# A change to a kernel

A Trainium2 kernel in Tile. Each change is traced through the code before it is run; then its result is given, and at the end why.

## The inputs

From the reference program:

~~~python
D_MODEL = 1024
BATCH = 1
SEQ = 1024
DEPTH = 2
GRID_W = 64
CTX_LEN = 256
EPS = 1e-6
F_GROUPS = 4
F_GROUP_DIM = D_MODEL // 16
F_WIDTH = F_GROUPS * F_GROUP_DIM
M_HEADS = 4
M_HEAD_DIM = 3 * D_MODEL // 32
M_WIDTH = M_HEADS * M_HEAD_DIM
M_CHUNK = 64
K_CONV = 5
A_HEADS = 4
A_NOPE = 64
A_ROPE = 32
A_V = 3 * D_MODEL // 32
A_WIDTH = A_HEADS * A_V
Q_LORA = D_MODEL // 4
KV_LORA = D_MODEL // 8
Q_BLOCK = 128
ROPE_THETA = 10000.0
MLP_HIDDEN = 4 * D_MODEL
IN_WIDTHS = (F_WIDTH, M_WIDTH, M_WIDTH, M_WIDTH, M_WIDTH, 4 * M_HEADS, Q_LORA, KV_LORA, A_ROPE)
IN_WIDTH = F_WIDTH + 4 * M_WIDTH + 4 * M_HEADS + Q_LORA + KV_LORA + A_ROPE
MIX_WIDTH = F_WIDTH + M_WIDTH + A_WIDTH
kernel_name = "hybrid_fourier_mlstm_mla_dit_block"
_drawn_inputs = setup_inputs
def setup_inputs(seed: int = 0) -> dict:
    key = jax.random.key(seed)
    ks = jax.random.split(key, 24)
    nrm = lambda k, shape, s: jax.random.normal(k, shape, jnp.float32) * s
    gain = lambda k, shape: 1.0 + 0.02 * jax.random.normal(k, shape, jnp.float32)
    f_bias = jnp.linspace(3.0, 6.0, M_HEADS, dtype=jnp.float32)
    z = jnp.zeros((M_HEADS,), jnp.float32)
    gate_base = jnp.concatenate([z, f_bias, z, f_bias])
    return {
        "x": nrm(ks[0], (BATCH, SEQ, D_MODEL), 1.0),
        "c": nrm(ks[1], (BATCH, D_MODEL), 1.0),
        "ctx": nrm(ks[2], (BATCH, CTX_LEN, D_MODEL), 1.0),
        "c_ctx": nrm(ks[3], (D_MODEL,), 1.0),
        "w_mod": nrm(ks[4], (DEPTH, D_MODEL, 6 * D_MODEL), 0.5 * D_MODEL ** -0.5),
        "b_mod": nrm(ks[5], (DEPTH, 6 * D_MODEL), 0.01),
        "g_norm1": gain(ks[6], (DEPTH, D_MODEL)),
        "g_norm2": gain(ks[7], (DEPTH, D_MODEL)),
        "w_in": nrm(ks[8], (DEPTH, D_MODEL, IN_WIDTH), D_MODEL ** -0.5),
        "b_gates": gate_base[None, :] + nrm(ks[9], (DEPTH, 4 * M_HEADS), 0.1),
        "conv_qk": nrm(ks[10], (DEPTH, K_CONV, 2 * M_WIDTH), K_CONV ** -0.5),
        "g_mlstm": gain(ks[11], (DEPTH, M_WIDTH)),
        "g_q_norm": gain(ks[12], (DEPTH, Q_LORA)),
        "g_kv_norm": gain(ks[13], (DEPTH, KV_LORA)),
        "w_uq": nrm(ks[14], (DEPTH, Q_LORA, A_HEADS * (A_NOPE + A_ROPE)), Q_LORA ** -0.5),
        "w_ukv": nrm(ks[15], (DEPTH, KV_LORA, A_HEADS * (A_NOPE + A_V)), KV_LORA ** -0.5),
        "w_out": nrm(ks[16], (DEPTH, MIX_WIDTH, D_MODEL), MIX_WIDTH ** -0.5),
        "w_up": nrm(ks[17], (DEPTH, D_MODEL, MLP_HIDDEN), D_MODEL ** -0.5),
        "w_down": nrm(ks[18], (DEPTH, MLP_HIDDEN, D_MODEL), MLP_HIDDEN ** -0.5),
        "g_final": gain(ks[19], (D_MODEL,)),
    }
def setup_inputs(seed=0):
    import zlib
    import numpy as np
    out = dict(_drawn_inputs(seed))
    spreads = {}
    factors = {'ctx': 3.681,
     'g_norm1': 8.0,
     'g_norm2': 4.488,
     'g_mlstm': 8.0,
     'g_q_norm': 8.0,
     'g_kv_norm': 8.0,
     'g_final': 2.858}
    for name, (base, spread) in spreads.items():
        noise = np.random.default_rng([zlib.crc32(name.encode()), seed]).standard_normal(out[name].shape)
        drawn = base * np.exp(spread * noise) if base else spread * noise
        out[name] = __import__('jax').numpy.asarray(drawn.astype(out[name].dtype))
    for name, factor in factors.items():
        out[name] = (out[name] * factor).astype(out[name].dtype)
    return out
~~~

## The kernel

This version passes the check below. Parts that the changes do not touch are left out, as marked.

~~~python
import concourse.bass as bass
import concourse.tile as tile
from concourse import mybir
F32 = mybir.dt.float32
F32R = mybir.dt.float32r
I32 = mybir.dt.int32
AF = mybir.ActivationFunctionType
ALU = mybir.AluOpType
AX = mybir.AxisListType
PSUM = bass.MemoryType.PSUM
D = 1024
NL = 1024
NCX = 256
NT = NL + NCX
EPS = 1e-6
HID = 4096
BLK = [(0, 512, 0), (512, 512, 0), (1024, 256, 1)]
V_C, V_BM, V_G1, V_G2, V_GF, V_CV, V_GM, V_GQ, V_GK, V_BG = 0, 16, 112, 128, 144, 152, 212, 218, 222, 224
NV = 226
# ... lines 20 to 22 left out
def build(tc, A, out, dbg=None):
    nc = tc.nc
    uid = [0]
    def nm(s):
        uid[0] += 1
        return f"{s}_{uid[0]}"
    seen, alias = {}, {}
    def T(pool, shape, dt=F32, tag=None, **kw):
        tag = alias.get(tag, tag)
        kw = seen.setdefault((id(pool), tag), kw)
        return pool.tile(list(shape), dt, tag=tag, name=nm(tag), **kw)
    keep = []
    class Pools:
        def __init__(self):
            self.l = []
        def __call__(self, name, bufs=1, side="left", space=None):
            kw = dict(name=nm(name), bufs=bufs, reuse_waits="tile")
            if space is not None:
                kw["space"] = space
            else:
                kw["side"] = side
            cm = tc.tile_pool(**kw)
            p = cm.__enter__()
            keep.append(p)
            self.l.append(cm)
            return p
        def close(self):
            for cm in reversed(self.l):
                cm.__exit__(None, None, None)
            self.l = []
    V, S, G, PE = nc.vector, nc.scalar, nc.gpsimd, nc.tensor
    def f32(ap):
        return ap.bitcast(F32)
    dram = Pools()
    dp = dram("dram", space=bass.MemoryType.DRAM)
    def DT(name, shape):
        return T(dp, shape, F32, tag=name)
    cpool = Pools()
    cst = cpool("const")
    ident = T(cst, [128, 128], tag="cst")
    nc.sync.dma_start(ident, A["cst"][:, :128])
    vec = T(cst, [128, NV], tag="vec")
# ... lines 65 to 67 left out
    modT = [T(cst, [128, 2, 48], tag=f"mod{l}") for l in range(2)]
    Gm = [[T(cst, [128, 2, 8], tag=f"G{l}{i}") for i in range(2)] for l in range(2)]
    gmh = T(cst, [128, 6], tag="gmh")
    V.tensor_scalar(gmh, vec[:, V_GM:V_GM + 6], 0.5, None, ALU.mult)
    cs = T(cst, [128, 8, 32], tag="cs")
    kcol = T(cst, [128, 4], tag="kcol")
    V.memset(kcol[:, 1:2], 2.282174203884313)
    def mm3(ps, lh, ll, rh, rl, first, last):
        PE.matmul(ps, lh, rh, start=first, stop=False)
        PE.matmul(ps, lh, rl, start=False, stop=False)
        PE.matmul(ps, ll, rh, start=False, stop=last)
# ... lines 79 to 89 stand in the diff
        V.tensor_scalar(hv, v, -0.5, None, ALU.mult)
        V.tensor_scalar(y.bitcast(I32), v.bitcast(I32), -0.5, 1597463007.0, ALU.mult, ALU.add)
        t = T(pool, [128, 16], tag="rs_t")[:rows, :n]
        for _ in range(3):
            V.tensor_tensor(t, y, y, ALU.mult)
            V.tensor_tensor(t, t, hv, ALU.mult)
            V.scalar_tensor_tensor(y, t, 1.5, y, ALU.add, ALU.mult)
    def rstd_bcast(ss, n, width, pool, psp, tag):
# ... lines 98 to 106 left out
        pb = T(psp, [128, 512], tag=tag)
        for t in range(nt):
            sl = slice(t * 128, (t + 1) * 128)
# ... lines 110 to 112 left out
    xs = [DT(f"xs{b}", [128, 8, BLK[b][1]]) for b in range(3)]
    dq = DT("dq", [384, NT])
    dk = DT("dk", [384, NT])
    dv = DT("dv", [NT, 768])
    du = DT("du", [256, NT])
    dg_ = DT("dgt", [16, NT])
    dA = DT("dA", [104, 1])
    dB = DT("dB", [104, 1])
    dmb = DT("dmb", [80, 1])
    dnu = DT("dnu", [80, 1])
    ddc = DT("ddc", [1, 80])
    dM = DT("dM", [104, 128])
# ... lines 125 to 147 stand in the diff
            sc = modT[l][:, w, 8 + 24 * i:16 + 24 * i]
            V.scalar_tensor_tensor(Gm[l][i][:, w], sc, 1.0, vec[:, (V_G1, V_G2)[i] + 8 * l:(V_G1, V_G2)[i] + 8 * l + 8],
                                   ALU.add, ALU.mult)
    def accum_ss(ss, x, j, pool, n):
        if j == 0:
            S.activation(ss[:, :n], x, AF.Square)
        else:
            sq = T(pool, [128, 512], tag="sq")
            S.activation(sq[:, :n], x, AF.Square)
            G.tensor_tensor(ss[:, :n], ss[:, :n], sq[:, :n], ALU.add)
    def modulate(l, i, b, xt, ss, h, pool, psp, tag):
# ... lines 159 to 177 stand in the diff
    th = T(wk, [128, 16], tag="gth")
    S.activation(th, gt, AF.Tanh)
# ... lines 180 to 190 stand in the diff
                ps = T(psA, [128, 4, 128], tag="tr", bufs=4)
                for i in range(4):
                    k = g * 4 + i
                    PE.transpose(ps[:, i, :], xi[:, k * 128:(k + 1) * 128], ident)
                (S.copy if g else V.tensor_copy)(xT[b][:, g * 4:g * 4 + 4, t * 128:(t + 1) * 128], ps)
# ... lines 196 to 203 stand in the diff
    st.close()
    order = [[8, 9, 0, 1, 2, 3, 4, 5, 6, 7], [9, 8, 7, 6, 5, 4, 3, 2, 1, 0]]
    for l in range(2):
# ... lines 207 to 213 stand in the diff
        aT = T(prep, [128, 104], tag="aT")
        wkT = T(prep, [128, 104], tag="wkT")
# ... lines 216 to 249 stand in the diff
            t0, n, w = BLK[b]
            ps = fm(r0, 0, b)
            gst = T(wk, [16, 512], tag="gst")
# ... lines 253 to 259 stand in the diff
        V.memset(Ft, 0.0)
        for d in range(2):
            for ty, tl in ((0, It), (1, Ft)):
                nc.sync.dma_start(tl[64 * d:64 * d + 40], dg_[(2 * d + ty) * 4:(2 * d + ty) * 4 + 4, :].rearrange("h (c t) -> (h c) t", t=128))
        ab = T(gp, [104, 128], tag="ab")
        S.activation(ab, Ft, AF.Abs)
        S.activation(ab, ab, AF.Exp, scale=-1.0)
        lf = T(gp, [104, 128], tag="lf")
        V.tensor_scalar(lf, ab, 2.0, None, ALU.add)
        V.reciprocal(lf, lf)
        V.tensor_tensor(ab, ab, lf, ALU.mult)
# ... lines 271 to 313 left out
        for d in range(2):
            sl = slice(40 * d, 40 * d + 40)
            nc.sync.dma_start(dmb[sl].rearrange("(h c) o -> h (c o)", h=4), mb[:, d])
            nc.sync.dma_start(dnu[sl].rearrange("(h c) o -> h (c o)", h=4), nU[:, d])
            nc.sync.dma_start(ddc[0, sl].rearrange("(h c) -> h c", h=4), dc[:, d])
        mc = T(gp, [104, 2], tag="mc")
        V.memset(mc, 0.0)
        for d in range(2):
            nc.sync.dma_start(mc[64 * d:64 * d + 40, 0:1], dmb[40 * d:40 * d + 40])
            nc.sync.dma_start(mc[64 * d:64 * d + 40, 1:2], dnu[40 * d:40 * d + 40])
# ... lines 324 to 333 stand in the diff
        for src, dst in ((a_, aT), (wkr, wkT), (cm, flT)):
            ps = T(pst, [128, 512], tag="t")
            PE.transpose(ps[:, :104], src, ident[:104, :104])
            V.tensor_copy(dst, ps[:, :104])
        do_gemv()
        r = unit(1)
        for b in range(3):
            t0, n, w = BLK[b]
            sets = [((0, 1), vec[:, V_GQ + 2 * l:V_GQ + 2 * l + 2], 256), ((3,), vec[:, V_GK + l:V_GK + l + 1], 128)]
            if w == 1 and not ctx_all:
                sets = sets[1:]
            for tiles, g, width in sets:
                s2 = T(wk, [128, 512], tag="s2", bufs=2)
                raw = []
                for j, i in enumerate(tiles):
                    ps = fm(r if i < 2 else r0, i % 2, b)
                    o = T(wk, [128, 512], tag="ev", bufs=2)
                    S.copy(o[:, :n], ps[:, :n])
                    raw.append(o)
                    accum_ss(s2, o[:, :n], j, wk, n)
                R = rstd_bcast(s2, n, width, wk, pst, "t")
                for j, o in enumerate(raw):
                    V.scalar_tensor_tensor(o[:, :n], o[:, :n], g[:, j:j + 1], R[:, :n], ALU.mult, ALU.mult)
                    if width == 256:
# ... lines 358 to 372 stand in the diff
        for ti in range(6):
            if ti % 2 == 0:
                r = unit(3 + ti // 2)
            dst = (dq, dk)[ti // 3]
            cx = ctx_all or ti >= 3
            W = 1286 if cx else 1028
            i = ti % 3
            if True:
                rb = T(wk, [128, 1286], tag="rb")
                G.memset(rb[:, 0:2], 0.0)
                G.memset(rb[:, 1026:1028], 0.0)
                if cx:
                    G.memset(rb[:, 1284:1286], 0.0)
                for b in range(3 if cx else 2):
                    t0, n, w = BLK[b]
# ... lines 388 to 397 left out
                V.scalar_tensor_tensor(ac[:, :W4], rb[:, :W4], 1.0, ac[:, :W4], ALU.add, ALU.mult)
                rows = slice(i * 128, (i + 1) * 128)
# ... lines 400 to 402 left out
            do_gemv()
        for u in range(3):
            r = unit(6 + u)
            for b in range(3 if (ctx_all or u < 2) else 2):
                t0, n, w = BLK[b]
                for t in range(n // 128):
# ... lines 409 to 415 stand in the diff
                    if nv:
                        S.copy(o[:, :nv], ps[:, :nv])
                    if nv < 256:
# ... lines 419 to 430 stand in the diff
        nc.sync.dma_start(msk, A["cst"][:, C_MK:C_MK + 256].rearrange("p (d t) -> p d t", d=2))
        def fourier(atp):
            tb = [T(atp, [128, 2, 4, 512], F32R, tag="tb", bufs=2) for _ in range(2)]
            cc = T(atp, [128, 2, 128], tag="cc")
            nc.sync.dma_start(cc, A["cst"][:, C_CC:C_CC + 256].rearrange("p (d t) -> p d t", d=2))
            for i in range(2):
                for hl in range(2):
                    nc.gpsimd.dma_start(tb[i][:, hl], A["dft"][:, i, hl])
            ar = T(atp, [1, 512], F32R, tag="ar")
            nc.gpsimd.dma_start(ar, A["cst"][0:1, C_AR:C_AR + 512])
            acol = T(atp, [128, 2], F32R, tag="acol")
# ... lines 442 to 447 left out
            for (o, N, scl) in ((0, NL, 1.0), (NL, NCX, 2.0))[:2 if ctx_all else 1]:
# ... lines 449 to 459 left out
                for src, M in ((up, CC), (um, SS)):
# ... lines 461 to 466 left out
                    ucs.append(uc)
                uh = T(atp, [1, 2, 256], F32R, tag="uh")
                ps = T(psS, [128, 512], tag="s")
                for i in range(2):
                    PE.matmul(ps[0:1, i * 128:(i + 1) * 128], uT[:, i, o + H:o + H + 1], CC, start=True, stop=True)
                split((uh[:, 0], uh[:, 1]), ps[0:1, :256], lo=V)
                for i in range(2):
                    sl = slice(i * 128, (i + 1) * 128)
                    pa = T(psS, [128, 512], tag="s")
                    st_ = (slice(None) if N == NL else slice(0, 512, 4))
                    for j in range(nt):
# ... lines 478 to 484 stand in the diff
                    for j in range(nt):
                        for hl in range(2):
                            PE.matmul(pc[:, 0:2], ucs[0][:, hl, j, sl], acol, start=(j + hl == 0), stop=False)
                    for hl in range(2):
                        PE.matmul(pc[:, 0:2], uh[:, hl, sl], acol[0:1, :], start=False, stop=hl == 1)
                    bs = T(atp, [128, 512], tag="bs")
                    S.activation(bs[:, :H], pb[:, :H], AF.Copy, scale=scl)
                    V.scalar_tensor_tensor(yt[:, i, o:o + H], pa[:, :H], scl, bs[:, :H], ALU.mult, ALU.subtract)
                    V.scalar_tensor_tensor(yt[:, i, o + H + 1:o + N][:, ::-1], pa[:, 1:H], scl, bs[:, 1:H], ALU.mult, ALU.add)
                    S.activation(yt[:, i, o + H:o + H + 1], pc[:, 0:1], AF.Copy, scale=scl)
            nc.sync.dma_start(dy[0:256].rearrange("(i p) t -> p i t", p=128)[:, :, :nn], yt[:, :, :nn])
        def tok(ci):
            return slice(ci * 128, (ci + 1) * 128)
# ... lines 498 to 504 left out
        def mlstm():
# ... lines 506 to 508 left out
            for p in range(9):
                for d in range(2):
# ... lines 511 to 517 left out
                    kt = T(mlp_, [128, 384], tag="kt", bufs=2)
# ... lines 519 to 536 left out
            for ci in range(10 if ctx_all else 8):
# ... lines 538 to 550 left out
                for d in range(2):
# ... lines 552 to 569 left out
                    po = T(psL, [128, 512], tag="l")
# ... lines 571 to 595 left out
                pt = T(psL, [128, 512], tag="l")
                for i in range(3):
                    PE.transpose(pt[:, i * 128:(i + 1) * 128], mo[:, i * 128:(i + 1) * 128], ident)
                ym = T(mlp_, [128, 3, 128], tag="ym", bufs=2)
                for i in range(3):
                    S.activation(ym[:, i], pt[:, i * 128:(i + 1) * 128], AF.Copy, scale=gmh[:, 3 * l + i:3 * l + i + 1])
                nc.sync.dma_start(dy[256:640].rearrange("(i p) t -> p i t", p=128)[:, :, tok(ci)], ym)
                yield
        scale = 96.0 ** -0.5
        def attention(atp):
            rope = T(atp, [128, NL], tag="rope")
            nc.sync.dma_start(rope[64:128], A["cst"][64:128, C_RP:C_RP + NL])
# ... lines 608 to 617 stand in the diff
                kr = krw[64:96, tt]
                if w == 0:
                    kr = T(atp, [96, 512], tag="qf", bufs=1)[64:96, :n]
                    t1 = T(atp, [96, 512], tag="q1")
                    V.tensor_tensor(kr, krw[64:96, tt], rope[64:96, tt], ALU.mult)
                    V.tensor_tensor(t1[64:96, :n], krw[96:128, tt], rope[96:128, tt], ALU.mult)
                    V.tensor_tensor(kr, kr, t1[64:96, :n], ALU.add)
                for i in range(2):
# ... lines 626 to 637 stand in the diff
                    tt = slice(t0, t0 + n)
                    ps = T(psS, [128, 512], tag="s")
# ... lines 640 to 646 stand in the diff
                    ps = T(psS, [128, 512], tag="s")
                    for k in range(2):
                        cols = slice(512 * k + 128 * h, 512 * k + 128 * h + 128)
                        mm3(ps[:, :n], wq[:, 0, cols], wq[:, 1, cols], cqn[:, 0, k, tt], cqn[:, 1, k, tt], k == 0, k == 1)
                    qf = T(atp, [96, 512], tag="qf", bufs=1)
                    if w == 0:
                        S.copy(qf[:64, :n], ps[:64, :n])
                        q1 = T(atp, [96, 512], tag="q1")
                        V.tensor_tensor(qf[64:96, :n], ps[64:96, :n], rope[64:96, tt], ALU.mult)
                        V.tensor_tensor(q1[64:96, :n], ps[96:128, :n], rope[96:128, tt], ALU.mult)
# ... lines 657 to 709 stand in the diff
        gens = [attention(mx("at")), mlstm()]
        ga, gm_ = gens
        alive = True
        while alive:
            alive = False
            for g, k in ((ga, 2), (gm_, 1)):
                for _ in range(k):
                    try:
                        next(g)
                        alive = True
                    except StopIteration:
                        pass
# ... lines 722 to 763 stand in the diff
        pst = mp("pst", bufs=2, space=PSUM)
        NG = HID // 256
        ss = [T(xp, [128, BLK[b][1]], tag=f"ss{b}") for b in range(3)]
        def up_block(wu, b):
            n = BLK[b][1]
            res = []
            for g in range(2):
                ps = T(psu, [128, 512], tag="u")
                for k in range(8):
                    mm3(ps[:, :n], wu[g][:, 0, k], wu[g][:, 1, k], h2[b][:, 0, k], h2[b][:, 1, k], k == 0, k == 7)
# ... lines 774 to 780 left out
        def down_block(wd, b, a, g):
            t0, n, w = BLK[b]
            for j in range(8):
                ps = T(psd, [128, 512], tag="d")
                sl = slice(j * 128, (j + 1) * 128)
                for i in range(2):
                    mm3(ps[:, :n], wd[i][:, 0, sl], wd[i][:, 1, sl], a[i][:, 0, :n], a[i][:, 1, :n], i == 0, i == 1)
                V.scalar_tensor_tensor(xT[b][:, j], ps[:, :n], modT[l][:, w, 40 + j:41 + j], xT[b][:, j], ALU.mult, ALU.add)
                if g == NG - 1:
# ... lines 790 to 809 stand in the diff
                    down_block(*pend)
                pend = (wd, b, a, g)
        down_block(*pend)
        if not last:
            hT = [T(bigp, [128, 2, 8, BLK[b][1]], F32R, tag=f"A{b}") for b in range(3)]
            for b in range(3):
                nc.sync.dma_start(xs[b], xT[b])
                modulate(l + 1, 0, b, xT[b], ss[b], hT[b], wk, pst, "t")
            mp.close()
# ... lines 819 to 829 stand in the diff
                    ot = T(wk, [128, 1024], tag="ot", bufs=2)
                    for g in range(2):
                        ps = T(psd, [128, 512], tag="d")
                        for i in range(4):
                            PE.transpose(ps[:, i * 128:(i + 1) * 128], xn[:, g * 4 + i, t * 128:(t + 1) * 128], ident)
                        (S.copy if g else V.tensor_copy)(ot[:, g * 512:(g + 1) * 512], ps)
# ... lines 836 to 842 stand in the diff
    import numpy as np
    g = {k: np.asarray(v) for k, v in inputs.items()}
    f = np.float32
    A = {"xl": np.ascontiguousarray(g["x"][0]), "xc": np.ascontiguousarray(g["ctx"][0]), "w_mod": np.ascontiguousarray(g["w_mod"])}
    kr = np.arange(2192, 2224)
    partner = lambda i: i.reshape(2, 2, 8)[:, ::-1].reshape(-1)
    R = lambda a, b: np.arange(a, b)
    cols = [np.concatenate([R(1792, 1808), np.resize(R(1792, 1808), 48), kr, partner(kr), R(2064, 2192)]), R(1808, 2064)]
    cols += [R(a, a + 256) for a in (0, 256, 512, 768, 1024, 1280, 1536)]
    w = g["w_in"].reshape(2, 8, 128, -1).transpose(0, 2, 1, 3)
# ... lines 853 to 901 left out
    hi = ((t.view(np.uint32) + np.uint32(0x800)) & np.uint32(0xFFFFF000)).view(f)
    t = np.stack([hi, t - hi], 1)
    A["dft"] = np.ascontiguousarray(t.reshape(2, 2, 4, 128, 512).transpose(3, 0, 1, 2, 4))
    return A
def make(A, dbg=None):
    import concourse.bacc as _bacc
    nc = _bacc.Bacc("TRN2", target_bir_lowering=False, num_devices=1)
    aps = {}
    for name, a in A.items():
        aps[name] = nc.dram_tensor(f"in_{name}", a.shape, mybir.dt.from_np(a.dtype), kind="ExternalInput").ap()
    o = nc.dram_tensor("out_0", (1024, 1024), F32, kind="ExternalOutput").ap()
    with tile.TileContext(nc) as tc:
        build(tc, aps, o, dbg)
    return nc
def kernel(**inputs):
    from concourse.bass_utils import run_bass_kernel_spmd
    A = host_arrays(inputs)
    nc = make(A)
    r = run_bass_kernel_spmd(nc, [{f"in_{k}": v for k, v in A.items()}], core_ids=[0])
    return r.results[0]["out_0"].reshape(1, 1024, 1024)
~~~

## The check

Each version is built for the chip and then run in the instruction-level simulator with its race detector on. The run must end, and the outputs must be finite and agree with the reference within bounds. A version can fail by a data race, a semaphore race, a deadlock, NaN or inf, wrong values, a read of memory that it has not written, or a refusal by the build. The simulator fills memory that was never written with NaN and refuses most reads of bytes that still belong to an earlier tile. Tile gives a tile its slot at its first write; tiles of one tag take their slots in the order in which the code first writes them, while other ready work may be reordered; a deadlock over slots is found when the kernel is built. The race detector takes semaphore waits and drains, with what follows from them, as order. Queue order serves between TensorE's matmuls and transposes, except in the row-tile case below; on another engine it does not order a compute instruction's write after an earlier compute instruction's read, whatever the distance. It also counts as data races, when nothing orders them, two engines on one PSUM bank and 32-partition quadrant, reads included; two matmuls from different row tiles of one tiling mode into one bank and quadrant; and two Pool instructions in which different Q7 cores both read or both write the same 16 partitions, the cores being counted from each operand's start partition. A wait on an engine's compute instruction covers its earlier compute instructions. Most reads of SBUF or PSUM bytes last written under another tensor's name are refused, padding included.

## Change 1, to the kernel above

~~~diff
--- before.py
+++ after.py
@@ -79,11 +79,15 @@
     def split(dst, src, hi=None, lo=None):
         (hi or S).activation(dst[0], src, AF.Copy) if (hi is None or hi is S) else hi.tensor_copy(dst[0], src)
         (lo or G).tensor_tensor(dst[1], src, f32(dst[0]), ALU.subtract)
-    def wload(pool, src, n, tag, lo=None):
-        f = T(pool, [128, n], tag=tag + "f")
-        nc.sync.dma_start(f, src)
-        r = T(pool, [128, 2, n], F32R, tag=tag + "r")
-        split((r[:, 0], r[:, 1]), f, lo=lo)
+    ring = None
+    def wunit(src):
+        f = T(ring, [128, 1024], tag="wf", bufs=2)
+        if len(src.shape) == 3:
+            nc.sync.dma_start(f.rearrange("p (k m) -> p k m", k=src.shape[1]), src)
+        else:
+            nc.sync.dma_start(f, src)
+        r = T(ring, [128, 2, 1024], F32R, tag="wr", bufs=6)
+        split((r[:, 0], r[:, 1]), f)
         return r
     def rstd_small(y, v, n, pool, rows=128):
         hv = T(pool, [128, 16], tag="rs_h")[:rows, :n]
@@ -125,23 +129,25 @@
     dW = DT("dW", [104, 128])
     dy = DT("dy", [1024, NT])
     dC = DT("dC", [2, 10, 96, 388])
+    dsm = DT("dsm", [4, 3, 512])
+    drc = DT("drc", [4, 3, 512])
     def gemv_round(l, r, pool, psp, tags):
         ps = T(psp, [128, 512], tag=tags[0])
         for k in range(8):
-            w = T(pool, [128, 1024], tag="gvw")
-            nc.sync.dma_start(w, A["w_mod"][l, k * 128:(k + 1) * 128, r * 1024:(r + 1) * 1024])
+            w = T(ring, [128, 2048], tag="wr")
+            nc.sync.dma_start(w, A["w_mod"][l, k * 128:(k + 1) * 128, r * 2048:(r + 1) * 2048])
             for j in range(4):
-                PE.matmul(ps[32 * j:32 * j + 32, :256], cs[:, k, :], w[:, j * 256:(j + 1) * 256], start=k == 0, stop=k == 7)
-        sb = T(pool, [128, 256], tag="gvs", bufs=1)
-        V.tensor_copy(sb, ps[:, :256])
+                PE.matmul(ps[32 * j:32 * j + 32, :], cs[:, k, :], w[:, j * 512:(j + 1) * 512], start=k == 0, stop=k == 7)
+        sb = T(pool, [128, 512], tag="ev")
+        V.tensor_copy(sb, ps)
         p2 = T(psp, [128, 4, 128], tag=tags[1])
-        for i in range(2):
+        for i in range(4):
             PE.transpose(p2[:, i, :], sb[:, i * 128:(i + 1) * 128], ident)
         for w in range(2):
             V.tensor_tensor(
-                modT[l][:, w, r * 8:(r + 1) * 8].rearrange("p (j i) -> p j i", j=4),
-                p2[:, 0:2, w::32].rearrange("p i j -> p j i"),
-                vec[:, V_BM + 48 * l + 8 * r:V_BM + 48 * l + 8 * r + 8].rearrange("p (j i) -> p j i", j=4),
+                modT[l][:, w, r * 16:(r + 1) * 16].rearrange("p (j i) -> p j i", j=4),
+                p2[:, :, w::32].rearrange("p i j -> p j i"),
+                vec[:, V_BM + 48 * l + 16 * r:V_BM + 48 * l + 16 * r + 16].rearrange("p (j i) -> p j i", j=4),
                 ALU.add)
     def make_G(l, i):
         for w in range(2):
@@ -159,19 +165,24 @@
         n, w = BLK[b][1], BLK[b][2]
         R = rstd_bcast(ss, n, D, pool, psp, tag)
         for k in range(8):
-            t = T(pool, [128, 512], tag="md_t")
-            V.scalar_tensor_tensor(t[:, :n], xt[:, k, :], Gm[l][i][:, w, k:k + 1], R[:, :n], ALU.mult, ALU.mult)
+            t = T(pool, [128, 512], tag="md_t")[:, :n]
+            V.scalar_tensor_tensor(t, xt[:, k, :], Gm[l][i][:, w, k:k + 1], R[:, :n], ALU.mult, ALU.mult)
             sh = modT[l][:, w, 24 * i + k:24 * i + k + 1]
-            S.activation(h[:, 0, k, :], t[:, :n], AF.Identity, bias=sh)
-            V.scalar_tensor_tensor(h[:, 1, k, :], t[:, :n], sh, f32(h[:, 0, k, :]), ALU.add, ALU.subtract)
-    big = Pools()
-    bigp = big("big")
+            if k % 3 == 0:
+                S.activation(h[:, 0, k, :], t, AF.Identity, bias=sh)
+                V.scalar_tensor_tensor(h[:, 1, k, :], t, sh, f32(h[:, 0, k, :]), ALU.add, ALU.subtract)
+            else:
+                S.activation(t, t, AF.Identity, bias=sh)
+                split((h[:, 0, k, :], h[:, 1, k, :]), t)
+    rg = Pools()
+    ring = rg("ring", side="right")
+    bigp = rg("big", side="right")
     hT = [T(bigp, [128, 2, 8, BLK[b][1]], F32R, tag=f"A{b}") for b in range(3)]
     st = Pools()
-    xp = st("xp", side="right")
+    xp = st("xp")
     xT = [T(xp, [128, 8, BLK[b][1]], tag=f"x{b}") for b in range(3)]
     ss = [T(xp, [128, BLK[b][1]], tag=f"ss{b}") for b in range(3)]
-    wk = st("startup", bufs=2, side="right")
+    wk = st("startup", bufs=1)
     psA = st("psA", bufs=2, space=PSUM)
     gt = T(wk, [128, 16], tag="gt")
     V.tensor_scalar(gt, vec[:, V_C:V_C + 16], 0.5, None, ALU.mult)
@@ -180,11 +191,10 @@
     V.memset(cs, 0.0)
     for w in range(2):
         V.scalar_tensor_tensor(cs[:, :, w], th[:, 8 * w:8 * w + 8], 1.0, gt[:, 8 * w:8 * w + 8], ALU.add, ALU.mult)
-    gvp = st("gvp", bufs=8, side="right")
     for b in range(3):
         t0, n, _ = BLK[b]
         for t in range(n // 128):
-            xi = T(wk, [128, 1024], tag="xin", bufs=4)
+            xi = T(wk, [128, 1024], tag="xin", bufs=3)
             src = A["xl"][t0 + t * 128:t0 + t * 128 + 128, :] if b < 2 else A["xc"][t * 128:t * 128 + 128, :]
             nc.sync.dma_start(xi, src)
             for g in range(2):
@@ -196,8 +206,7 @@
         nc.sync.dma_start(xs[b], xT[b])
         for k in range(8):
             accum_ss(ss[b], xT[b][:, k, :], k, wk, n)
-    gemv_round(0, 0, gvp, psA, ("gv", "tr"))
-    gemv_round(0, 1, gvp, psA, ("gv", "tr"))
+    gemv_round(0, 0, wk, psA, ("gv", "tr"))
     make_G(0, 0)
     for b in range(3):
         modulate(0, 0, b, xT[b], ss[b], hT[b], wk, psA, "gv")
@@ -207,7 +216,7 @@
         last = l == 1
         ctx_all = not last
         ap_ = Pools()
-        prep = ap_("prep", side="right")
+        prep = ap_("prep")
         cqn = T(prep, [128, 2, 2, NT], F32R, tag="cqn")
         ckn = T(prep, [128, 2, NT], F32R, tag="ckn")
         krw = T(prep, [128, NT], tag="krw")
@@ -216,34 +225,27 @@
         flT = T(prep, [128, 104], tag="flT")
         decb = T(prep, [96, 80], tag="decb")
         ip = Pools()
-        wp = ip("w", side="right")
-        wk = ip("wk", side="right")
-        gvp = ip("gvp", bufs=2, side="right") if l == 0 else None
+        wk = ip("wk")
         psm = ip("psm", bufs=4, space=PSUM)
         pst = ip("pst", bufs=2, space=PSUM)
-        gv = [(0, 2), (0, 3), (0, 4), (0, 5)] + [(1, i) for i in range(6)] if l == 0 else []
+        gv = [(0, 1), (0, 2), (1, 0), (1, 1), (1, 2)] if l == 0 else []
         def unit(u):
-            r = T(wp, [128, 2, 8, 256], F32R, tag="wr", bufs=2)
-            for q in range(4):
-                f = T(wp, [128, 2, 256], tag="wf", bufs=3)
-                s_ = slice(2 * q, 2 * q + 2)
-                nc.sync.dma_start(f, A["w_in"][l, u, :, s_, :])
-                split((r[:, 0, s_], r[:, 1, s_]), f)
-            return r
+            return [wunit(A["w_in"][l, u, :, 4 * q:4 * q + 4, :]).rearrange("p l (k m) -> p l k m", k=4) for q in range(2)]
         def fm(r, i, b):
             n = BLK[b][1]
             ps = T(psm, [128, 512], tag="mm")
+            sl = slice(i * 128, (i + 1) * 128)
             for k in range(8):
-                sl = slice(i * 128, (i + 1) * 128)
-                mm3(ps[:, :n], r[:, 0, k, sl], r[:, 1, k, sl], hT[b][:, 0, k, :], hT[b][:, 1, k, :], k == 0, k == 7)
+                w_ = r[k // 4]
+                mm3(ps[:, :n], w_[:, 0, k % 4, sl], w_[:, 1, k % 4, sl], hT[b][:, 0, k, :], hT[b][:, 1, k, :], k == 0, k == 7)
             return ps
         def do_gemv():
             if gv:
                 a = gv.pop(0)
-                gemv_round(*a, gvp, pst, ("t", "t"))
-                if a[1] == 1:
+                gemv_round(*a, wk, pst, ("t", "t"))
+                if a[1] == 0:
                     make_G(a[0], 0)
-                if a[1] == 4:
+                if a[1] == 2:
                     make_G(a[0], 1)
         r0 = unit(0)
         for b in range(3):
@@ -253,7 +255,7 @@
             S.activation(gst[:, :n], ps[:16, :n], AF.Identity, bias=vec[:16, V_BG + l:V_BG + l + 1])
             nc.sync.dma_start(dg_[:, t0:t0 + n], gst[:, :n])
             S.copy(krw[64:128, t0:t0 + n], ps[64:128, :n])
-        gp = ip("gp", side="right")
+        gp = ip("gp")
         It = T(gp, [104, 128], tag="It")
         Ft = T(gp, [104, 128], tag="Ft")
         V.memset(It, 0.0)
@@ -324,10 +326,10 @@
         nc.sync.dma_start(decb, ddc.partition_broadcast(96) if False else ddc.to_broadcast([96, 80]))
         V.tensor_scalar(cm, cm, mc[:, 0:1], None, ALU.max)
         nc.sync.dma_start(dM, cm)
-        wi = T(gp, [104, 128], tag="wi")
+        wi = T(gp, [104, 128], tag="It")
         S.activation(wi, cm, AF.Exp, bias=mc[:, 0:1], scale=-1.0)
         nc.sync.dma_start(dW, wi)
-        wkr = T(gp, [104, 128], tag="wkr")
+        wkr = T(gp, [104, 128], tag="lf")
         S.activation(wkr, a_, AF.Exp, bias=mc[:, 1:2])
         V.tensor_tensor(cm, cm, bt, ALU.add)
         S.activation(cm, cm, AF.Exp, bias=kcol[:104, 1:2], scale=-1.0)
@@ -358,15 +360,6 @@
                         split((cqn[:, 0, j, t0:t0 + n], cqn[:, 1, j, t0:t0 + n]), o[:, :n], lo=V)
                     else:
                         split((ckn[:, 0, t0:t0 + n], ckn[:, 1, t0:t0 + n]), o[:, :n], lo=V)
-        do_gemv()
-        r = unit(2)
-        for i in range(2):
-            for b in range(3 if ctx_all else 2):
-                t0, n, w = BLK[b]
-                ps = fm(r, i, b)
-                o = T(wk, [128, 512], tag="ev", bufs=2)
-                S.copy(o[:, :n], ps[:, :n])
-                nc.sync.dma_start(du[i * 128:(i + 1) * 128, t0:t0 + n], o[:, :n])
         do_gemv()
         cvh = T(wk, [128, 30], tag="cvh")
         V.tensor_copy(cvh, vec[:, V_CV + 30 * l:V_CV + 30 * l + 30])
@@ -409,7 +402,7 @@
                     ps = T(psm, [128, 512], tag="mm")
                     for k in range(8):
                         sl = slice(t * 128, (t + 1) * 128)
-                        mm3(ps[:, :256], hT[b][:, 0, k, sl], hT[b][:, 1, k, sl], r[:, 0, k, :], r[:, 1, k, :], k == 0, k == 7)
+                        mm3(ps[:, :256], hT[b][:, 0, k, sl], hT[b][:, 1, k, sl], r[k // 4][:, 0, k % 4, :], r[k // 4][:, 1, k % 4, :], k == 0, k == 7)
                     rows = slice(t0 + t * 128, t0 + (t + 1) * 128)
                     nv = (256, 128, 0)[u]
                     o = T(wk, [128, 256], tag="vo", bufs=2)
@@ -419,12 +412,21 @@
                         S.activation(o[:, nv:], ps[:, nv:256], AF.Tanh, scale=0.5)
                     nc.sync.dma_start(dv[rows, u * 256:(u + 1) * 256], o)
             do_gemv()
+        r = unit(2)
+        for i in range(2):
+            for b in range(3 if ctx_all else 2):
+                t0, n, w = BLK[b]
+                ps = fm(r, i, b)
+                o = T(wk, [128, 512], tag="ev", bufs=2)
+                S.copy(o[:, :n], ps[:, :n])
+                nc.sync.dma_start(du[i * 128:(i + 1) * 128, t0:t0 + n], o[:, :n])
         ip.close()
-        big.close()
+        rg.close()
         mx = Pools()
         mlp_ = mx("ml")
-        psS = mx("psS", bufs=3, space=PSUM)
-        psT = mx("psT", bufs=2, space=PSUM)
+        psS = mx("psS", bufs=2, space=PSUM)
+        psM = mx("psM", bufs=2, space=PSUM)
+        psT = mx("psT", bufs=1, space=PSUM)
         psV = mx("psV", bufs=1, space=PSUM)
         psL = mx("psL", bufs=2, space=PSUM)
         msk = T(mlp_, [128, 2, 128], tag="msk")
@@ -478,7 +480,7 @@
                         mm3(pa[:, :H], ucs[0][:, 0, j, sl], ucs[0][:, 1, j, sl], tb[0][:, 0, j, st_], tb[0][:, 1, j, st_], j == 0, False)
                     PE.matmul(pa[:, :H], uh[:, 0, sl], ar[:, :H], start=False, stop=False)
                     PE.matmul(pa[:, :H], uh[:, 1, sl], ar[:, :H], start=False, stop=True)
-                    pb = T(psS, [128, 512], tag="s")
+                    pb = T(psM, [128, 512], tag="m")
                     for j in range(nt):
                         mm3(pb[:, :H], ucs[1][:, 0, j, sl], ucs[1][:, 1, j, sl], tb[1][:, 0, j, st_], tb[1][:, 1, j, st_], j == 0, j == nt - 1)
                     pc = T(psT, [128, 512], tag="t")
@@ -608,10 +610,13 @@
             wq = T(atp, [128, 2, 1024], F32R, tag="wq")
             wkv = T(atp, [128, 2, 640], F32R, tag="wkv")
             for w_, src, n in ((wq, A["w_uq"][l], 1024), (wkv, A["w_ukv"][l], 640)):
-                f = T(atp, [128, NT], tag="P", bufs=2)
+                f = T(atp, [128, 1024], tag="wfa", bufs=1)
                 nc.sync.dma_start(f[:, :n], src)
                 split((w_[:, 0], w_[:, 1]), f[:, :n])
-            KT = [T(atp, [96, 2, NT], F32R, tag=f"KT{i}") for i in range(2)]
+            KT = [T(atp, [97, 2, NT], F32R, tag=f"KT{i}") for i in range(2)]
+            for i in range(2):
+                V.memset(f32(KT[i][96:97, 0]), -1.0)
+                V.memset(f32(KT[i][96:97, 1]), 0.0)
             for b in range(3):
                 t0, n, w = BLK[b]
                 tt = slice(t0, t0 + n)
@@ -626,12 +631,14 @@
                     split((KT[i][64:96, 0, tt], KT[i][64:96, 1, tt]), kr, lo=V)
             for h in range(4):
                 if h % 2 == 0:
-                    Vt = T(atp, [128, 2, 10, 192], F32R, tag="Vt")
+                    Vt = T(atp, [128, 2, 10, 2, 97], F32R, tag="Vt")
+                    V.memset(f32(Vt[:, 0, :, :, 96:97]), 1.0)
+                    V.memset(f32(Vt[:, 1, :, :, 96:97]), 0.0)
                     for t in range(10):
                         ps = T(psS, [128, 512], tag="s")
                         cols = slice(256 + 96 * h, 256 + 96 * h + 192)
                         mm3(ps[:, :192], ckn[:, 0, tok(t)], ckn[:, 1, tok(t)], wkv[:, 0, cols], wkv[:, 1, cols], True, True)
-                        split((Vt[:, 0, t], Vt[:, 1, t]), ps[:, :192], lo=V)
+                        split((Vt[:, 0, t, :, 0:96], Vt[:, 1, t, :, 0:96]), ps[:, :192].rearrange("p (h e) -> p h e", h=2), lo=V)
                 K = KT[h % 2]
                 for b in range(3):
                     t0, n, w = BLK[b]
@@ -640,7 +647,7 @@
                     cols = slice(64 * h, 64 * h + 64)
                     mm3(ps[:64, :n], wkv[:, 0, cols], wkv[:, 1, cols], ckn[:, 0, tt], ckn[:, 1, tt], True, True)
                     split((K[0:64, 0, tt], K[0:64, 1, tt]), ps[:64, :n], lo=V)
-                Q = T(atp, [96, 2, NT], F32R, tag="Q", bufs=1)
+                Q = T(atp, [97, 2, NT], F32R, tag="Q", bufs=1)
                 for b in range(3 if ctx_all else 2):
                     t0, n, w = BLK[b]
                     tt = slice(t0, t0 + n)
@@ -657,53 +664,48 @@
                         V.tensor_tensor(qf[64:96, :n], qf[64:96, :n], q1[64:96, :n], ALU.add)
                     else:
                         S.copy(qf[:, :n], ps[:96, :n])
-                    split((Q[:, 0, tt], Q[:, 1, tt]), qf[:, :n], lo=G)
+                    split((Q[:96, 0, tt], Q[:96, 1, tt]), qf[:, :n], lo=G)
                 yield
-                for qb in range(5 if ctx_all else 4):
-                    kts = list(range(10)) if qb < 4 else [8, 9]
-                    kbs = [0, 1, 2] if qb < 4 else [2]
-                    PT = [T(atp, [128, 2, 5, 256], F32R, tag="PT", bufs=3) for _ in range(2 if qb < 4 else 1)]
-                    for qs in range(2):
-                        qt = slice(qb * 256 + qs * 128, qb * 256 + qs * 128 + 128)
-                        mx3 = T(atp, [128, 8], tag="mx3", bufs=2)
-                        pss = []
+                for qb in range(3 if ctx_all else 2):
+                    q0, nq, w = BLK[qb]
+                    tt = slice(q0, q0 + nq)
+                    kts = list(range(10)) if w == 0 else [8, 9]
+                    kbs = [0, 1, 2] if w == 0 else [2]
+                    mx4 = T(atp, [128, 4, 4], tag="mx4", bufs=2)
+                    m1 = T(atp, [128, 4], tag="m1", bufs=2)
+                    nqt = nq // 128
+                    pr = T(psT, [128, 512], tag="t")
+                    for qs in range(nqt):
                         for i, b in enumerate(kbs):
                             t0, n, _ = BLK[b]
-                            ps = T(psS, [128, 512], tag="s")
-                            mm3(ps[:, :n], Q[:, 0, qt], Q[:, 1, qt], K[:, 0, t0:t0 + n], K[:, 1, t0:t0 + n], True, True)
-                            V.tensor_reduce(mx3[:, i:i + 1], ps[:, :n], AX.X, ALU.max)
-                            pss.append(ps)
-                        nb = len(kbs)
-                        V.tensor_reduce(mx3[:, 3:4], mx3[:, :nb], AX.X, ALU.max)
-                        V.tensor_scalar(mx3[:, 3:4], mx3[:, 3:4], -scale, None, ALU.mult)
-                        Pm = T(atp, [128, NT], tag="P", bufs=2)
-                        for i, b in enumerate(kbs):
-                            t0, n, _ = BLK[b]
-                            S.activation(Pm[:, t0:t0 + n], pss[i][:, :n], AF.Exp, bias=mx3[:, 3:4], scale=scale, accum_out=mx3[:, 4 + i:5 + i])
-                        if nb > 1:
-                            V.tensor_reduce(mx3[:, 7:8], mx3[:, 4:4 + nb], AX.X, ALU.add)
-                            V.reciprocal(mx3[:, 7:8], mx3[:, 7:8])
-                        else:
-                            V.reciprocal(mx3[:, 7:8], mx3[:, 4:5])
-                        k0 = kts[0] * 128
-                        V.tensor_scalar(Pm[:, k0:], Pm[:, k0:], mx3[:, 7:8], None, ALU.mult)
-                        for gk in (((0, 1, 2, 3), (4,), (5, 6, 7, 8), (9,)) if nb > 1 else ((8, 9),)):
-                            pt = T(psT, [128, 4, 128], tag="t")
-                            for i, kt in enumerate(gk):
-                                PE.transpose(pt[:, i, :], Pm[:, kt * 128:(kt + 1) * 128], ident)
-                            pp, o_ = (PT[gk[0] // 5], gk[0] % 5) if nb > 1 else (PT[0], gk[0] - 8)
-                            ks = slice(o_, o_ + len(gk))
-                            qs_ = slice(qs * 128, qs * 128 + 128)
-                            split((pp[:, 0, ks, qs_], pp[:, 1, ks, qs_]), pt[:, :len(gk), :], lo=V)
-                        yield
+                            ps = T(psM, [128, 512], tag="m")
+                            PE.matmul(ps[:, :n], Q[:96, 0, q0 + qs * 128:q0 + qs * 128 + 128], K[:96, 0, t0:t0 + n], start=True, stop=True)
+                            V.tensor_reduce(mx4[:, qs, i:i + 1], ps[:, :n], AX.X, ALU.max)
+                        V.tensor_reduce(m1[:, qs:qs + 1], mx4[:, qs, :len(kbs)], AX.X, ALU.max)
+                        PE.transpose(pr[0:1, qs * 128:(qs + 1) * 128], m1[:, qs:qs + 1], ident)
+                    split((Q[96:97, 0, tt], Q[96:97, 1, tt]), pr[0:1, :nq], lo=V)
                     po = T(psV, [128, 512], tag="v")
-                    vs = slice((h % 2) * 96, (h % 2) * 96 + 96)
                     for kt in kts:
-                        pp, o_ = (PT[kt // 5], kt % 5) if nb > 1 else (PT[0], kt - 8)
-                        mm3(po[:96, :256], Vt[:, 0, kt, vs], Vt[:, 1, kt, vs], pp[:, 0, o_, :], pp[:, 1, o_, :], kt == kts[0], kt == kts[-1])
-                    ya = T(atp, [96, 256], tag="ya", bufs=2)
-                    S.copy(ya, po[:96, :256])
-                    nc.sync.dma_start(dy[640 + 96 * h:736 + 96 * h, qb * 256:qb * 256 + 256], ya)
+                        ps = T(psS, [128, 512], tag="s")
+                        mm3(ps[:, :nq], K[:, 0, tok(kt)], K[:, 1, tok(kt)], Q[:, 0, tt], Q[:, 1, tt], True, True)
+                        pf = T(atp, [128, 512], tag="P", bufs=3)
+                        S.activation(pf[:, :nq], ps[:, :nq], AF.Exp, scale=scale)
+                        PT = T(atp, [128, 2, 512], F32R, tag="PT", bufs=5)
+                        split((PT[:, 0, :nq], PT[:, 1, :nq]), pf[:, :nq], hi=V)
+                        mm3(po[:97, :nq], Vt[:, 0, kt, h % 2], Vt[:, 1, kt, h % 2], PT[:, 0, :nq], PT[:, 1, :nq], kt == kts[0], kt == kts[-1])
+                        if kt % 2:
+                            yield
+                    ya = T(atp, [97, 512], tag="ya", bufs=2)
+                    S.copy(ya[:, :nq], po[:97, :nq])
+                    nc.sync.dma_start(dsm[h, qb:qb + 1, :nq], ya[96:97, :nq])
+                    rc = T(atp, [128, 4], tag="rc", bufs=2)
+                    nc.sync.dma_start(rc[:, :nqt], dsm[h, qb, :nq].rearrange("(c p) -> p c", p=128))
+                    V.reciprocal(rc[:, :nqt], rc[:, :nqt])
+                    nc.sync.dma_start(drc[h, qb, :nq].rearrange("(c p) -> p c", p=128), rc[:, :nqt])
+                    Rb = T(atp, [96, 512], tag="Rb", bufs=2)
+                    nc.sync.dma_start(Rb[:, :nq], drc[h, qb:qb + 1, :nq].to_broadcast([96, nq]))
+                    G.tensor_tensor(ya[:96, :nq], ya[:96, :nq], Rb[:, :nq], ALU.mult)
+                    nc.sync.dma_start(dy[640 + 96 * h:736 + 96 * h, tt], ya[:96, :nq])
         fp = Pools()
         fourier(fp("fo"))
         fp.close()
@@ -722,42 +724,50 @@
         mx.close()
         ap_.close()
         nb = 3 if ctx_all else 2
-        big = Pools()
-        bigp = big("big")
+        rg = Pools()
+        ring = rg("ring", side="right")
+        bigp = rg("big", side="right")
         yT = [T(bigp, [128, 2, 8, BLK[b][1]], F32R, tag=f"A{b}") for b in range(nb)]
         xpp = Pools()
-        xp = xpp("xp", side="right")
+        xp = xpp("xp")
         xT = [T(xp, [128, 8, BLK[b][1]], tag=f"x{b}") for b in range(3)]
         ss = [T(xp, [128, BLK[b][1]], tag=f"ss{b}") for b in range(3)]
         op = Pools()
-        wp = op("w", bufs=2, side="right")
-        wk = op("wk", bufs=2, side="right")
+        wk = op("wk", bufs=2)
         psm = op("psm", bufs=6, space=PSUM)
         pst = op("pst", bufs=2, space=PSUM)
+        wo = [wunit(A["w_out"][l, j]).rearrange("p l (k m) -> p l k m", k=8) for j in range(1)]
         for k in range(8):
             for b in range(nb):
                 t0, n, w = BLK[b]
-                yf = T(wk, [128, 512], tag="yf", bufs=4)
+                yf = T(wk, [128, 512], tag="yf", bufs=3)
                 nc.sync.dma_start(yf[:, :n], dy[k * 128:(k + 1) * 128, t0:t0 + n])
                 split((yT[b][:, 0, k], yT[b][:, 1, k]), yf[:, :n], lo=V)
+        def out_tile(j, b):
+            t0, n, w = BLK[b]
+            r = wo[j]
+            xo = T(wk, [128, 512], tag="xo", bufs=2)
+            nc.sync.dma_start(xo[:, :n], xs[b][:, j])
+            ps = T(psm, [128, 512], tag="mm")
+            for k in range(8):
+                mm3(ps[:, :n], r[:, 0, k], r[:, 1, k], yT[b][:, 0, k], yT[b][:, 1, k], k == 0, k == 7)
+            V.scalar_tensor_tensor(xT[b][:, j], ps[:, :n], modT[l][:, w, 16 + j:17 + j], xo[:, :n], ALU.mult, ALU.add)
+            accum_ss(ss[b], xT[b][:, j], j, wk, n)
         for j in range(8):
-            r = wload(wp, A["w_out"][l, j], 1024, "wo").rearrange("p l (k m) -> p l k m", k=8)
-            for b in range(nb):
-                t0, n, w = BLK[b]
-                xo = T(wk, [128, 512], tag="xo", bufs=4)
-                nc.sync.dma_start(xo[:, :n], xs[b][:, j])
-                ps = T(psm, [128, 512], tag="mm")
-                for k in range(8):
-                    mm3(ps[:, :n], r[:, 0, k], r[:, 1, k], yT[b][:, 0, k], yT[b][:, 1, k], k == 0, k == 7)
-                V.scalar_tensor_tensor(xT[b][:, j], ps[:, :n], modT[l][:, w, 16 + j:17 + j], xo[:, :n], ALU.mult, ALU.add)
-                accum_ss(ss[b], xT[b][:, j], j, wk, n)
+            if j:
+                wo.append(wunit(A["w_out"][l, j]).rearrange("p l (k m) -> p l k m", k=8))
+            if j < 4:
+                for b in range(nb):
+                    out_tile(j, b)
+        for b in range(nb):
+            for j in range(4, 8):
+                out_tile(j, b)
         h2 = [T(bigp, [128, 2, 8, BLK[b][1]], F32R, tag=f"A{b}") for b in range(nb)]
         for b in range(nb):
             modulate(l, 1, b, xT[b], ss[b], h2[b], wk, pst, "t")
         op.close()
         mp = Pools()
-        wp = mp("w", side="right")
-        wk = mp("wk", side="right")
+        wk = mp("wk")
         alias["sq"] = alias["rb_d"] = alias["md_t"] = "rr"
         psu = mp("psu", bufs=3, space=PSUM)
         psd = mp("psd", bufs=3, space=PSUM)
@@ -790,20 +800,8 @@
                     accum_ss(ss[b], xT[b][:, j], j, wk, n)
         pend = None
         for g in range(NG):
-            wu = [wload(wp, A["w_up"][l, 2 * g + i], 1024, "wu").rearrange("p l (k m) -> p l k m", k=8) for i in range(2)] if False else None
-            wu, wd = [], []
-            for i in range(2):
-                f = wp.tile([128, 1024], F32, tag="wf", name=nm("wf"), bufs=2)
-                nc.sync.dma_start(f, A["w_up"][l, 2 * g + i])
-                r = wp.tile([128, 2, 1024], F32R, tag="wu", name=nm("wu"), bufs=3)
-                split((r[:, 0], r[:, 1]), f)
-                wu.append(r.rearrange("p l (k m) -> p l k m", k=8))
-            for i in range(2):
-                f = wp.tile([128, 1024], F32, tag="wf", name=nm("wf"), bufs=2)
-                nc.sync.dma_start(f, A["w_dn"][l, 2 * g + i])
-                r = wp.tile([128, 2, 1024], F32R, tag="wd", name=nm("wd"), bufs=2 if nb == 3 else 4)
-                split((r[:, 0], r[:, 1]), f)
-                wd.append(r)
+            wu = [wunit(A["w_up"][l, 2 * g + i]).rearrange("p l (k m) -> p l k m", k=8) for i in range(2)]
+            wd = [wunit(A["w_dn"][l, 2 * g + i]) for i in range(2)]
             for b in range(nb):
                 a = up_block(wu, b)
                 if pend is not None:
@@ -819,11 +817,11 @@
             alias.clear()
             xpp.close()
         else:
-            fo = [T(bigp, [128, 2, 8, BLK[b][1]], F32R, tag=f"A{b}") for b in range(2)]
+            fo = [T(bigp, [128, 2, 8, BLK[b][1]], F32, tag=f"A{b}") for b in range(2)]
             for b in range(2):
                 t0, n, _ = BLK[b]
                 R = rstd_bcast(ss[b], n, D, wk, pst, "t")
-                xn = f32(fo[b][:, 0])
+                xn = fo[b][:, 0]
                 for k in range(8):
                     V.scalar_tensor_tensor(fo[b][:, 0, k], xT[b][:, k], vec[:, V_GF + k:V_GF + k + 1], R[:, :n], ALU.mult, ALU.mult)
                 for t in range(n // 128):
@@ -836,7 +834,7 @@
                     nc.sync.dma_start(out[t0 + t * 128:t0 + (t + 1) * 128, :], ot)
             mp.close()
             xpp.close()
-            big.close()
+            rg.close()
     cpool.close()
     dram.close()
 def host_arrays(inputs):
~~~

### Trace

1. The diff, hunk by hunk.
 - `wload` goes; `wunit` allocates `wf` (bufs=2, 4096 B) and `wr` (bufs=6, 8192 B) from a shared `ring`.
 - New DRAM `dsm`, `drc`.
 - `gemv_round` takes its weights from `T(ring, [128, 2048], tag="wr")`, uses 512 columns per row strip, 4 transposes and 16 modulation columns per round.
 - `modulate` splits two thirds of its columns through `split`.
 - `ring` and `big` open on the right, `xp`/`startup` on the left; startup keeps one gemv round.
 - `prep`, `wk`, `gp` change side; `unit` returns two `wunit` halves; `fm` indexes `r[k // 4]`; the gemv list shrinks to 5.
 - `wi` and `wkr` take the tags `It` and `lf`.
 - `unit(2)` moves after the v loop, and that loop indexes halves.
 - PSUM pools become psS 2, psM 2, psT 1, psV 1, psL 2.
 - Attention is turned over: row 96 of K and Q carries the maximum, column 96 of Vt gives the sum in row 96 of `po`, and normalisation goes through `dsm`/`drc`.
 - Output projection, MLP weights and final norm use `wunit` and the new pools.

2. `gemv_round` arithmetic. Does the new column map agree? r=0 loads columns 0:2048, strip j has 512 columns, chunk i has 128, so modulation column 4j+i. The destination `r*16:(r+1)*16` viewed "(j i)" is 16 = 4×4, and `p2[:, :, w::32]` is [128,4,4], turned to (j,i). Three rounds give 48. `make_G(0, 0)` reads columns 8:16, in round 0; `make_G(.., 1)` reads 32:40, in round 2, matching `a[1] == 2`. The matmul output is 512 fp32, one 2 KiB bank. It closes.

3. Slot counts for tag `wr`. How many slots does the ring really have? `T` does `kw = seen.setdefault((id(pool), tag), kw)`, so the keywords of the first call on a (pool, tag) pair hold for every later call. The pool is `ring = rg("ring", side="right")`, and `Pools.__call__` has `bufs=1` by default. The first `T(ring, ..., tag="wr")` therefore matters.

4. Order of calls for layer 0. `wunit` is only defined at the top, with `ring = None`. Startup opens the ring, loads `xin` tiles and transposes them, then calls `gemv_round(0, 0, wk, psA, ("gv", "tr"))`. Inside, k=0 runs `w = T(ring, [128, 2048], tag="wr")` with no bufs. So `seen[(id(ring), "wr")] = {}`. The startup lines up to there are all printed and hold no `wunit` call. Every later `wr` on this ring, including `T(ring, [128, 2, 1024], F32R, tag="wr", bufs=6)`, passes `{}` to `pool.tile`, so it gets the pool default: one slot of 8192 B.

5. Startup with one slot. k=0: DMA into the slot, four matmuls, release. k=1 waits for those matmuls; k=7 likewise. Nothing holds two `wr` tiles, so this only runs serially.

6. Layer 0, `r0 = unit(0)`. The list comprehension calls `wunit` for q=0 and q=1. Call q=0 first writes tile X in the only slot by `split`. Call q=1 first writes tile Y, and that write needs X released. X is released after all its readers. `fm(r0, 0, 0)` reads X for k=0..3 and Y for k=4..7; then `fm(r0, 0, 1)` reads X again at k=0..3. Later `fm(r if i < 2 else r0, i % 2, b)` with i=3 reads `r0`'s X once more.

7. Can X be released before Y is written? X's later reads, in `fm(r0, 0, 1)`, stand after Y's reads of `fm(r0, 0, 0)` in TensorE program order, which could be thought reorderable by the scheduler. The first `fm` accumulates b=0, the next b=1, in separate `mm` tiles with psm bufs=4, so the three k=0..3 halves could be issued early. The i=3 reads of X must still come before release. There `r = unit(1)` stands between: its two `wr` tiles are first written after Y, by tag order. In the q-norm set for b=0, `ps = fm(r, ...)` precedes `fm(r0, 1, b)`. The `mm` slots are first written in code order. The i=3 tile for b=0 is the sixth `mm` tile of the layer (three for the gates, two for i=0,1, then i=3). The sixth needs two of the five earlier tiles released: a gate block's tile is free only when it has been evacuated by `S.activation(gst...)` and `S.copy(krw...)`, and the fourth and fifth need `unit(1)`'s `wr` tiles, which are first written after Y. That evacuation needs Y's matmuls k=4..7 of the same block. Y needs X's release, X's release needs the sixth `mm` tile, and that needs Y. The cycle closes whatever reordering is allowed.

8. Does a second ring have the same trouble? After `rg.close()`, a new ring object is made; `keep` holds old pools so ids do not repeat. Its first `wr` call is `wunit(A["w_out"][l, j])` with bufs=6. There `wo[4..7]` hold four slots in the last loop; MLP group g holds four with `pend` keeping two of the previous, six in all. That ring is sound.

9. Remaining places. PSUM banks in the mix stage are 2+2+1+1+2 = 8. Row 96: KT rows are set to -1.0 and 0.0, Q row 96 is written by `split` from `pr[0:1, :nq]` before the score matmuls read all 97 rows; its `lo=V` subtract has one PSUM and one SBUF input, so the Vector-engine two-SBUF-input quadrant hazard does not arise. The max uses `Q[:96]`, `K[:96]`. Vt column 96 is 1.0 and 0.0. `po` row 96 is copied to `ya` and stored to `dsm` before the reload. `G.tensor_tensor(ya...)` has SBUF operands only, as the Trainium skill's PSUM page requires of GpSimd.

10. `wi` on `It` and `wkr` on `lf`: both tags have one slot, and the readers of the old tiles lie partly in the unprinted lines 271 to 313. `wi` and `wkr` are written after the printed uses of `cm` and `a_`; the printed lines show no later read of `It` or `lf`. No fault is shown.

11. Space in the first ring is eased by one `wr` slot: 8192 + 8192 B rather than 57344 B, beside 81920 B of `big`. The layer-0 MLP total includes unprinted `wk` tiles and cannot be formed.

12. Weighing: the fault of steps 4 to 7 is certain on every schedule and is met when slots are assigned at build. The forecast is a slot deadlock on ring tag `wr` at `unit(0)`, because the gemv tile fixes the tag at one slot before `bufs=6` is ever given.

Verdict before the run: it deadlocks (chance of passing: 4 in 100).

### Result

The version deadlocked.

~~~text
DeadlockException: Deadlock detected!
Tile wr_171_623 (needed by I-624, InstActivation from kernel.py::80) is waiting for a slot of tag 'wr' of pool 'ring_34' (bufs=1); all of that tag's slots are held by wr_169_618.
Tile wf_212_875 (needed by I-876, InstDMACopy from kernel.py::86) is waiting for a slot of tag 'wf' of pool 'ring_34' (bufs=2); all of that tag's slots are held by wf_170_621, wf_210_870.
Tile rb_315_1569 (needed by I-1570, InstMemset from kernel.py::375) is waiting for a slot of tag 'rb' of pool 'wk_165' (bufs=1); all of that tag's slots are held by rb_299_1417.
If the tiles on a line above must be live at the same time, raise bufs= for their tag or give some of them another tag.
  line 917, in kernel: nc = make(A)
  line 911, in make: with tile.TileContext(nc) as tc:
~~~

## Trying a fix

Steps 4 to 7 found this fault: `wr_171_623` waits in `ring_34` (bufs=1), held by `wr_169_618`. The same slip in `gemv_round` fixes `ev` at one slot before the q-norm's `raw` list holds two; its `sb` can share the transient tag `sq`.

~~~diff
--- before.py
+++ after.py
@@ -135,9 +135,9 @@
         ps = T(psp, [128, 512], tag=tags[0])
         for k in range(8):
-            w = T(ring, [128, 2048], tag="wr")
+            w = T(ring, [128, 2048], tag="wr", bufs=6)
             nc.sync.dma_start(w, A["w_mod"][l, k * 128:(k + 1) * 128, r * 2048:(r + 1) * 2048])
             for j in range(4):
                 PE.matmul(ps[32 * j:32 * j + 32, :], cs[:, k, :], w[:, j * 512:(j + 1) * 512], start=k == 0, stop=k == 7)
-        sb = T(pool, [128, 512], tag="ev")
+        sb = T(pool, [128, 512], tag="sq")
         V.tensor_copy(sb, ps)
         p2 = T(psp, [128, 4, 128], tag=tags[1])
~~~

Six `wr` slots hold both halves of `r0` and of the next unit, and `ev` again gets bufs=2 from its first call. The first ring grows to 57344 B beside 81920 B of `big`; layer 1 needs the same room from a ring that already has six slots, so space likely suffices. The remaining risk is a fault so far hidden in the mix stage, where left-out mLSTM lines run beside the new attention. Chance of passing: 74 in 100.

The patched version passed the check.

The pass confirms that with six `wr` slots, and with `sb` kept out of `ev`, the build finishes, the room suffices and the outputs agree; the patched version was not run on a chip. The patch cures the fault and keeps the shared ring. `sb` and the squares now take turns in `sq`. The `ev` hunk was not tested alone, and its "fixes `ev` at one slot" assumes no earlier `ev` call in left-out lines.

## Why change 1 failed

The rule comes from the code: `seen.setdefault((id(pool), tag), kw)` keeps the keywords of a tag's first call, and a later `bufs` is dropped. In change 1 the ring's first `wr` call is the one in `gemv_round`, which passes no `bufs`, so the tag has one slot. The first half of `unit(0)` holds it while the second half waits, as the message shows. Before the change these callers shared no tag: the split weights of `unit` had `bufs=2` in their own pool `wp`, the gemv tile was `gvw` in `gvp`, and `sb` was `gvs`.

The same rule likely bears on `ev`, whose first printed `bufs=2` follows a `do_gemv()`; no run showed that fault.

On a chip. The build stops while the instructions are being ordered, so no program exists and nothing reaches a chip.

On a chip. The build stops while the instructions are being ordered, so no program exists and nothing reaches a chip.

The trace in hindsight. Steps 3, 4, 6 and 7 decided it. Step 10 is false in "written after the printed uses of `cm` and `a_`": after `wi`, `cm` is added to `bt` and exponentiated, and both `cm` and `a_` are transposed. Step 1 is false in "row 96 of K and Q carries the maximum": K's row is -1.0 and 0.0, as step 9 has it. Step 1 is also false in "splits two thirds of its columns": `k % 3 == 0` holds for k = 0, 3 and 6, so five of the eight go through `split`. Its last item is false for the final norm, which loads no weights and does not call `wunit`. Step 10 also rested on left-out lines. The trace missed that `sb` with tag `ev` likely pins that tag to one slot. The first result says nothing of the attention rewrite; the patched version passed with that rewrite in place.

To carry over. Where a helper keeps the first call's keywords per pool and tag, and a change makes two callers share a tag, find which call runs first and which `bufs` it passes, for every tag shared, then count the tiles that must be live together.
